# A change to a kernel

A Trainium2 kernel in Tile. Each change is traced through the code before it is run; then its result is given, and at the end why.

## The inputs

From the reference program:

~~~python
D_MODEL = 1024
BATCH = 1
SEQ = 512
DEPTH = 2
GRID_W = 64
CTX_LEN = 256
N_MIXERS = 3
N_MOD = 9
D_FF = 2816
MACARON_W = 0.5
NORM_EPS = 1e-6
NEG_INF = -1e9
DA_HEADS = 8
DA_HEAD_DIM = 64
DA_Q_BLOCK = 128
ROPE_BASE = 10000.0
ROPE_PAIRS = DA_HEAD_DIM // 4
NA_HEADS = 16
NA_HEAD_DIM = D_MODEL // NA_HEADS
NA_ROWS = 8
NA_COLS = 16
RW_HEAD = 64
RW_HEADS = D_MODEL // RW_HEAD
RW_DECAY_LORA = 64
RW_AAA_LORA = 64
RW_GATE_LORA = 160
RW_LN_EPS = 64e-5
kernel_name = 'hybrid_diffattn_natten_rwkv7_dit'
_drawn_inputs = setup_inputs
def setup_inputs(seed: int = 0) -> dict:
    key = jax.random.key(seed)
    ks = iter(jax.random.split(key, 48))
    f32 = jnp.float32
    D, F = D_MODEL, D_FF
    n_a, n_b, n_c = [len(range(m, DEPTH, N_MIXERS)) for m in range(N_MIXERS)]
    def nrm(shape, scale):
        return jax.random.normal(next(ks), shape, f32) * scale
    def gain(shape):
        return 1.0 + nrm(shape, 0.05)
    return {
        'x': nrm((BATCH, SEQ, D), 1.0),
        'c': nrm((BATCH, D), 1.0),
        'ctx': nrm((BATCH, CTX_LEN, D), 1.0),
        'c_ctx': nrm((D,), 1.0),
        'ada_w': nrm((DEPTH, D, N_MOD * D), 0.5 * D ** -0.5),
        'ada_b': nrm((DEPTH, N_MOD * D), 0.02),
        'norm_g': gain((DEPTH, 6, D)),
        'ffn_w_in': nrm((DEPTH, 2, D, 2 * F), D ** -0.5),
        'ffn_w_out': nrm((DEPTH, 2, F, D), F ** -0.5),
        'da_w_in': nrm((n_a, D, 3 * D), D ** -0.5),
        'da_w_out': nrm((n_a, D, D), D ** -0.5),
        'da_lambda': nrm((n_a, 4, DA_HEAD_DIM), 0.1),
        'da_subln_g': gain((n_a, 2 * DA_HEAD_DIM)),
        'na_w_in': nrm((n_b, D, 3 * D), D ** -0.5),
        'na_w_out': nrm((n_b, D, D), D ** -0.5),
        'na_rpb': nrm((n_b, NA_HEADS, 2 * NA_ROWS - 1, 2 * NA_COLS - 1), 0.2),
        'rw_mu': jax.random.uniform(next(ks), (n_c, 6, D), f32),
        'rw_w_in': nrm((n_c, D, 3 * D), D ** -0.5),
        'rw_w_out': nrm((n_c, D, D), D ** -0.5),
        'rw_w0': jax.random.uniform(next(ks), (n_c, 2, D), f32, -6.0, -1.0),
        'rw_w1': nrm((n_c, 2, D, RW_DECAY_LORA), D ** -0.5),
        'rw_w2': nrm((n_c, 2, RW_DECAY_LORA, D), 0.1 * RW_DECAY_LORA ** -0.5),
        'rw_a0': nrm((n_c, 2, D), 0.1),
        'rw_a1': nrm((n_c, 2, D, RW_AAA_LORA), D ** -0.5),
        'rw_a2': nrm((n_c, 2, RW_AAA_LORA, D), RW_AAA_LORA ** -0.5),
        'rw_g1': nrm((n_c, D, RW_GATE_LORA), D ** -0.5),
        'rw_g2': nrm((n_c, RW_GATE_LORA, D), RW_GATE_LORA ** -0.5),
        'rw_k_k': 0.85 + nrm((n_c, D), 0.05),
        'rw_k_a': gain((n_c, D)),
        'rw_r_k': nrm((n_c, RW_HEADS, RW_HEAD), 0.1),
        'rw_ln_g': gain((n_c, D)),
        'rw_ln_b': nrm((n_c, D), 0.02),
    }
def setup_inputs(seed=0):
    import zlib
    import numpy as np
    out = dict(_drawn_inputs(seed))
    spreads = {}
    factors = {'da_subln_g': 3.453, 'na_rpb': 5.283}
    for name, (base, spread) in spreads.items():
        noise = np.random.default_rng([zlib.crc32(name.encode()), seed]).standard_normal(out[name].shape)
        drawn = base * np.exp(spread * noise) if base else spread * noise
        out[name] = __import__('jax').numpy.asarray(drawn.astype(out[name].dtype))
    for name, factor in factors.items():
        out[name] = (out[name] * factor).astype(out[name].dtype)
    return out
~~~

## The kernel

This version passes the check below. Parts that the changes do not touch are left out, as marked.

~~~python
import math
from contextlib import ExitStack, contextmanager
import concourse.bass as bass
import concourse.tile as tile
from concourse import mybir
from concourse.masks import make_identity
from concourse._compat import with_exitstack
STAGE = 0
F32 = mybir.dt.float32
F32R = mybir.dt.float32r
BF16 = mybir.dt.bfloat16
AF = mybir.ActivationFunctionType
ALU = mybir.AluOpType
AX = mybir.AxisListType
PSUM = bass.MemoryType.PSUM
DRAM = bass.MemoryType.DRAM
P = 128
D = 1024
KC = D // P
DFF = 2816
NF = DFF // P
NCTX = 256
NLAT = 512
NTOK = NCTX + NLAT
NT = NTOK // P
# ... lines 26 to 43 left out
    da_subln: bass.AP,
    na_w_in: bass.AP,
    na_w_out: bass.AP,
    rpb_pad: bass.AP,
    rope_cs: bass.AP,
    na_neg: bass.AP,
    out: bass.AP,
):
    nc = tc.nc
    const = ctx.enter_context(tc.tile_pool(name="const", bufs=1))
# ... lines 54 to 60 stand in the diff
    meanmat = const.tile([P, P], F32, name="meanmat")
    nc.vector.memset(meanmat, 1.0 / 128.0)
    mhalf = const.tile([P, 1], F32, name="mhalf")
    nc.vector.memset(mhalf, -0.5)
    epsc = const.tile([P, 1], F32, name="epsc")
    nc.vector.memset(epsc, EPS)
    pick = const.tile([P, 2, 2], F32R, name="pick")
    pick32 = pick.bitcast(F32)
# ... lines 69 to 74 stand in the diff
    odram = [dram.tile([P, NTOK], F32, name=f"od{u}") for u in range(KC)]
    mdram = [[dram.tile([2, D], F32, name=f"md{l}_{m}") for m in range(9)] for l in range(2)]
# ... lines 77 to 85 stand in the diff
        if dst is None:
            hi = wpool.tile(shape, F32R, tag="whi", name=name + "h")
            lo = wpool.tile(shape, F32R, tag="wlo", name=name + "l")
        else:
            hi, lo = dst
        nc.scalar.copy(hi, src)
        nc.vector.tensor_tensor(out=lo, in0=src, in1=hi.bitcast(F32), op=ALU.subtract)
        return hi, lo
    def mm3(ps, lhs, rhs, first=True, last=True):
        for n, (i, j) in enumerate(PASSES):
            nc.tensor.matmul(ps, lhsT=lhs[i], rhs=rhs[j], start=first and n == 0, stop=last and n == 2)
    svec = const.tile([P, 2 * KC], F32, name="svec")
# ... lines 98 to 126 stand in the diff
                w, ada_w[l, k2 * 256 : (k2 + 1) * 256, m * D : (m + 1) * D].rearrange("(k p) n -> p k n", p=P)
# ... lines 128 to 139 stand in the diff
            w = pool.tile([P, D], F32, tag="araw", name=f"ar{l}{m}{k}", bufs=2)
            nc.sync.dma_start(w, ada_w[l, k * P : (k + 1) * P, m * D : (m + 1) * D])
            for j, acc in enumerate(accs):
                if k == 0:
                    nc.vector.tensor_scalar(acc, w, s2[:, j, k : k + 1], None, ALU.mult)
                else:
                    nc.vector.scalar_tensor_tensor(acc, w, s2[:, j, k : k + 1], acc, ALU.mult, ALU.add)
            yield
        hl = []
        for j, acc in enumerate(accs):
            hi = pool.tile([P, D], F32R, tag="ahi", name=f"ahi{j}_{l}{m}")
            nc.scalar.copy(hi, acc)
            lo = pool.tile([P, D], F32R, tag="alo", name=f"alo{j}_{l}{m}")
# ... lines 153 to 158 stand in the diff
            ops = [(j, x) for j, pr in enumerate(hl) for x in pr]
            for n, (j, x) in enumerate(ops):
                nc.tensor.matmul(
                    ps[0:2, :], lhsT=pick[:, j, :], rhs=x[:, hf * 512 : (hf + 1) * 512],
# ... lines 163 to 169 stand in the diff
        for j in kinds:
            r = pool.tile([P, D], F32, tag=f"{tag}{j}", name=f"{tag}{j}_{l}{m}")
            nc.sync.dma_start(r, mdram[l][m][j].partition_broadcast(P))
            got[j] = r
        return got
    def kind(t):
        return 1 if t < 2 else 0
    def rstd_of(pool, src, junk, name):
        ss = pool.tile([P, 1], F32, tag="ss", name=name + "s", bufs=4)
        nc.scalar.activation(junk, src, AF.Square, scale=1.0 / 32.0, accum_out=ss)
        r = pool.tile([P, 1], F32, tag="rs", name=name + "r", bufs=4)
# ... lines 181 to 195 stand in the diff
            tp = tp.rearrange("p (k n) -> p k n", k=n)
            for k in range(n):
                nc.tensor.transpose(tp[:, k, :], un[:, (k0 + k) * P : (k0 + k + 1) * P], ident)
            cs = (slice(None), slice(k0, k0 + n), slice(t * P, (t + 1) * P))
# ... lines 200 to 205 stand in the diff
        return h
    def post_steps(pool, tiles, ys, hs, rows, later, name):
        yns, rs = [], []
        for n, t in enumerate(tiles):
            yn = pool.tile([P, D], F32, tag="yn", name=f"{name}_{t}n", bufs=3)
            rs.append(rstd_of(pool, ys[n], yn, f"{name}_{t}y"))
            yns.append(yn)
# ... lines 213 to 238 stand in the diff
        def add(self, g):
            self.gens.append(g)
        def step(self, n=1):
            for _ in range(n):
                while self.gens:
                    try:
                        next(self.gens[0])
                        break
                    except StopIteration:
                        self.gens.pop(0)
# ... lines 249 to 263 left out
    def sublayer_posts(pool, tiles, ys, hs, l, m_gate, nxt, name, later):
        kinds = sorted({kind(t) for t in tiles})
        grow = rows_for(pool, l, m_gate, kinds, "G")
        if nxt is not None:
            arow = rows_for(pool, nxt[0], nxt[1] + 1, kinds, "A")
            brow = rows_for(pool, nxt[0], nxt[1], kinds, "B")
            rows = {"G": grow, "A": arow, "B": brow}
        else:
            rows = {"G": grow}
        g = post_steps(pool, tiles, ys, hs, rows, later, name)
        next(g)
        if later:
            late.append(g)
        else:
            for _ in g:
                pass
    late = []
    def late_step(n=1):
        for _ in range(n):
            while late:
                if next(late[0], "end") == "end":
# ... lines 285 to 291 stand in the diff
            c0 = tiles[0] * P
            cols = slice(c0, c0 + n)
            nm = f"f{l}{j}{si}"
            ys = [psum_y(f"{nm}y{t}") for t in tiles]
            pend = None
            for f in range(NF):
                if f % 2 == 0:
                    ra = wraw([P, KC, 256], f"{nm}a{f}")
                    nc.sync.dma_start(ra, w_in[:, f * P : f * P + 256].rearrange("(k p) n -> p k n", p=P))
                    rb = wraw([P, KC, 256], f"{nm}b{f}")
# ... lines 302 to 311 left out
                sa = pool.tile([P, 3 * P], F32, tag="sa", name=f"{nm}sa{f}")
                nc.scalar.activation(sa[:, 0:n], pa[:, 0:n], AF.Silu)
                pb = psum_g(f"{nm}pb{f}")
                for k in range(KC):
                    mm3(pb[:, 0:n], [w[:, k, :] for w in wb], (uhi[:, k, cols], ulo[:, k, cols]), k == 0, k == KC - 1)
                h = pool.tile([P, 3 * P], F32, tag="hf", name=f"{nm}h{f}")
                nc.vector.tensor_tensor(out=h[:, 0:n], in0=pb[:, 0:n], in1=sa[:, 0:n], op=ALU.mult)
                hh = pool.tile([P, 3 * P], F32R, tag="hh", name=f"{nm}hh{f}")
                hl = pool.tile([P, 3 * P], F32R, tag="hl", name=f"{nm}hl{f}")
                split(h[:, 0:n], None, "", (hh[:, 0:n], hl[:, 0:n]))
                late_step()
                wo = split(ro[:, e, :], [P, D], f"{nm}wo{f}")
                if pend is not None:
                    accumulate(ys, tiles, pend[0], pend[1], pend[2] == 0, False)
# ... lines 326 to 332 stand in the diff
            sublayer_posts(pool, tiles, ys, hs, l, 6 * j + 2, nxt, nm, si + 1 < len(sets) or more)
        work.drain()
    def outproj(pool, l, w_out, sets, nxt, more=False):
        for si, tiles in enumerate(sets):
            n = len(tiles) * P
# ... lines 338 to 345 stand in the diff
                wo = split(ro[:, u % 2, :], [P, D], f"{nm}w{u}")
                o = pool.tile([P, 3 * P], F32, tag="hf", name=f"{nm}o{u}")
                nc.sync.dma_start(o[:, 0:n], odram[u][:, cols])
                hh = pool.tile([P, 3 * P], F32R, tag="hh", name=f"{nm}hh{u}")
                hl = pool.tile([P, 3 * P], F32R, tag="hl", name=f"{nm}hl{u}")
                split(o[:, 0:n], None, "", (hh[:, 0:n], hl[:, 0:n]))
                accumulate(ys, tiles, (hh, hl), wo, u == 0, u == KC - 1)
                late_step(2)
            sublayer_posts(pool, tiles, ys, hs, l, 5, nxt, nm, si + 1 < len(sets) or more)
    def raw_cols(w, c0, nm):
# ... lines 356 to 358 left out
    def v_steps(pool, w, p2, nm, got):
        raw = raw_cols(w, 2 * D + p2 * 256, f"{nm}rv{p2}")
        parts = [split(raw[:, 4 * q : 4 * q + 4, :], [P, 4, 256], f"{nm}wv{p2}{q}") for q in range(2)]
# ... lines 362 to 364 left out
        for tt in range(NT // 2):
            ps = psum_g(f"{nm}pv{p2}{tt}").rearrange("p (j n) -> p j n", j=2)
# ... lines 367 to 380 left out
    def project(wp, lo, n, nm, evac):
        ps = psum_g(nm)
# ... lines 383 to 388 left out
    def pump(gen, n):
        for _ in range(n):
            if next(gen, "end") == "end":
                return
    def attend(nslot, qk, vs, scores, values, rate, pattern):
        def stream():
            v = iter(())
            for u in range(1, 8):
                if u % 2 == 1 and u < 7:
                    v = vs((u + 1) // 2)
                g = qk(u)
                for x in pattern:
                    src = v if x == "V" else g
                    if next(src, "end") != "end":
                        yield u
                for src in [g] + ([v] if u % 2 == 0 else []):
                    for _ in src:
                        yield u
                yield -u
        filler = stream()
        ready = [0]
        def fill(n, need=0):
            while n > 0 or ready[0] < need:
                x = next(filler, None)
                if x is None:
                    return
                if x < 0:
                    ready[0] = -x
                n -= x > 0
        g, v = qk(0), vs(0)
        for x in pattern:
# ... lines 420 to 443 stand in the diff
        nc.sync.dma_start(lv, da_lambda.rearrange("a d -> (a d)").partition_broadcast(P).rearrange("p (a d) -> p a d", a=4))
        lp = pool.tile([P, 2, 64], F32, name="lp", bufs=1)
        lv2 = lv.rearrange("p (b c) d -> p b c d", c=2)
        nc.vector.tensor_tensor(out=lp, in0=lv2[:, :, 0, :], in1=lv2[:, :, 1, :], op=ALU.mult)
# ... lines 448 to 454 stand in the diff
        def roped(wp, scale, u, x, got):
            nm = f"da{x}{u}"
            hi = pool.tile([P, NTOK], F32R, tag=f"{x}h", name=nm + "h", bufs=2)
            lo = pool.tile([P, NTOK], F32R, tag=f"{x}l", name=nm + "l", bufs=2)
            got[x] = (hi, lo)
            def plain(ps):
                c = slice(0, NCTX)
                nc.scalar.activation(hi[:, c], ps, AF.Copy, scale=scale)
                nc.vector.scalar_tensor_tensor(lo[:, c], ps, scale, hi[:, c].bitcast(F32), ALU.mult, ALU.subtract)
            def rotated(ps):
# ... lines 465 to 475 left out
        raws = {}
        made = [dict() for _ in range(8)]
        def qk(u):
            e = u % 2
            if e == 0:
                for n, x in enumerate("qk"):
                    raws[x] = raw_cols(w, n * D + u * P, f"dar{x}{u}")
            for x, scale in (("q", 0.125), ("k", 1.0)):
                wp = split(raws[x][:, :, e * P : (e + 1) * P], [P, KC, P], f"daw{x}{u}")
                yield from roped(wp, scale, u, x, made[u])
# ... lines 486 to 536 stand in the diff
            sq, oo = made[u]["sq"], made[u]["oo"]
            vc = slice((u % 2) * P, (u % 2 + 1) * P)
            av = psum_g(f"av{u}{qp}")[:, 0:256]
            for kt in range(nkt):
                mm3(av, [x[:, kt, vc] for x in made[u]["v"]], [x[:, kt, :] for x in pt], kt == 0, kt == nkt - 1)
            cols = slice(qp * 256, (qp + 1) * 256)
            nc.scalar.activation(sq[:, cols], av, AF.Square)
# ... lines 544 to 557 stand in the diff
        nc.sync.dma_start(neg, na_neg)
        first = (0, 0, 1, 2)
        count = (2, 3, 3, 2)
        masks = (0, 2, 2, 5)
        cover = ((0, 256), (0, 384), (128, 384), (256, 256))
        def plain(wp, scale, u, x, regions, got):
            nm = f"na{x}{u}"
            hi = pool.tile([P, NTOK], F32R, tag=f"{x}h", name=nm + "h", bufs=2)
            lo = pool.tile([P, NTOK], F32R, tag=f"{x}l", name=nm + "l", bufs=2)
            got[x] = (hi, lo)
# ... lines 568 to 574 left out
        made = [dict() for _ in range(8)]
        def qk(u):
# ... lines 577 to 583 left out
        def vs(p2):
            yield from v_steps(pool, w, p2, "na", made[2 * p2])
            made[2 * p2 + 1]["v"] = made[2 * p2]["v"]
        def bias_of(head):
            bp = pool.tile([P, 265], F32, tag="bp", name=f"bp{head}", bufs=2)
            nc.sync.dma_start(bp, rpb_pad[head])
            bias = pool.tile([P, 7, P], F32, tag="bias", name=f"bias{head}", bufs=2)
            for m, dl in enumerate((0, 1, -1, 0, 1, -1, 0)):
                base = bp[:, 16 * (dl + 1) : 16 * (dl + 1) + 1]
                view = bass.AP(tensor=base.tensor, offset=base.offset, ap=[list(base.ap[0]), [31, 8], [1, 16]])
                nc.gpsimd.tensor_tensor(
                    out=bias[:, m, :].rearrange("p (a b) -> p a b", a=8), in0=view,
                    in1=neg[:, m, :].rearrange("p (a b) -> p a b", a=8), op=ALU.add,
# ... lines 597 to 660 stand in the diff
            for kt in range(6):
                c0, n = (0, NLAT) if kt < 2 else cover[kt - 2]
                mm3(av[:, c0 : c0 + n], [x[:, kt, vc] for x in made[u]["v"]],
                    [x[:, kt, c0 : c0 + n] for x in pt], kt == 0, kt == 5)
            if j == 0:
                made[u]["oo"] = pool.tile([P, NLAT], F32, tag="oo", name=f"oo{u}", bufs=2)
            rows = slice(64 * j, 64 * j + 64)
# ... lines 668 to 674 stand in the diff
            work.add(mods_steps(pool, l, m, both))
# ... lines 676 to 700 stand in the diff
        for t in range(from_t, NT):
# ... lines 702 to 721 stand in the diff
            if stage > 2:
                mods(mp, 0, (8,))
                mods(mp, 1, (0, 1))
                ffn(mp, 0, 1, full, (1, 0) if stage > 3 else None, work, stage > 3)
            if stage > 3:
# ... lines 727 to 733 stand in the diff
            if stage == 5:
                for t in range(2):
                    h = load_h(mp, t, hdram[t], f"fin{t}")
                    nc.sync.dma_start(out[t * P : (t + 1) * P, :], h)
            if stage > 5:
                mods(mp, 1, (8,), both=False)
                ffn(mp, 1, 1, lat, None, work)
def kernel(**inputs):
    import numpy as np
# ... lines 743 to 745 left out
    x, ctx = np.asarray(inputs["x"]), np.asarray(inputs["ctx"])
    lat = x.reshape(8, 4, 16, D).transpose(1, 0, 2, 3).reshape(NLAT, D)
    hin = np.concatenate([ctx.reshape(NCTX, D), lat], axis=0)
# ... lines 749 to 753 left out
    row = (n % P) // 16
# ... lines 755 to 762 left out
    for m, (b, dl) in enumerate(((0, 0), (0, 1), (1, -1), (1, 0), (1, 1), (3, -1), (3, 0))):
        qc = 16 * b + qci
        kc = 16 * (b + dl) + qci
        st = np.clip(qc - 8, 0, 48)
# ... lines 767 to 781 left out
    args = [
        nc.dram_tensor(k, a.shape, mybir.dt.from_np(a.dtype), kind="ExternalInput").ap() for k, a in arrays.items()
    ]
    n_out = NTOK if STAGE else NLAT
    args.append(nc.dram_tensor("out_0", (n_out, D), F32, kind="ExternalOutput").ap())
# ... lines 787 to 795 left out
~~~

## The check

Each version is built for the chip and then run in the instruction-level simulator with its race detector on. The run must end, and the outputs must be finite and agree with the reference within bounds. A version can fail by a data race, a semaphore race, a deadlock, NaN or inf, wrong values, a read of memory that it has not written, or a refusal by the build. The simulator fills memory that was never written with NaN and refuses most reads of bytes that still belong to an earlier tile. Tile gives a tile its slot at its first write; tiles of one tag take their slots in the order in which the code first writes them, while other ready work may be reordered; a deadlock over slots is found when the kernel is built. The race detector takes semaphore waits and drains, with what follows from them, as order. Queue order serves between TensorE's matmuls and transposes, except in the row-tile case below; on another engine it does not order a compute instruction's write after an earlier compute instruction's read, whatever the distance. It also counts as data races, when nothing orders them, two engines on one PSUM bank and 32-partition quadrant, reads included; two matmuls from different row tiles of one tiling mode into one bank and quadrant; and two Pool instructions in which different Q7 cores both read or both write the same 16 partitions, the cores being counted from each operand's start partition. A wait on an engine's compute instruction covers its earlier compute instructions. Most reads of SBUF or PSUM bytes last written under another tensor's name are refused, padding included.

## Change 1, to the kernel above

~~~diff
--- before.py
+++ after.py
@@ -54,7 +54,7 @@
     wpool = ctx.enter_context(tc.tile_pool(name="wpool", bufs=3))
     upool = ctx.enter_context(tc.tile_pool(name="upool", bufs=1))
     psg = ctx.enter_context(tc.tile_pool(name="psg", bufs=2, space=PSUM))
-    big = {}
+    psy = ctx.enter_context(tc.tile_pool(name="psy", bufs=3, space=PSUM))
     dram = ctx.enter_context(tc.tile_pool(name="dram", bufs=1, space=DRAM))
     ident = const.tile([P, P], F32, name="ident")
     make_identity(nc, ident)
@@ -69,6 +69,12 @@
     nc.vector.memset(pick32, 0.0)
     nc.vector.memset(pick32[:, 0, 0:1], 1.0)
     nc.vector.memset(pick32[:, 1, 1:2], 1.0)
+    sel = const.tile([4, 2, P], F32, name="sel")
+    for j in range(2):
+        nc.vector.tensor_tensor(
+            out=sel[:, j, :], in0=ident[0:4, j : j + 1].to_broadcast([4, P]),
+            in1=ident[0:4, j + 2 : j + 3].to_broadcast([4, P]), op=ALU.add,
+        )
     uhi = upool.tile([P, KC, NTOK], F32R, name="uhi")
     ulo = upool.tile([P, KC, NTOK], F32R, name="ulo")
     hdram = [dram.tile([P, D], F32, name=f"hd{t}") for t in range(NT)]
@@ -77,9 +83,7 @@
     def psum_g(name):
         return psg.tile([P, 512], F32, tag="g", name=name)
     def psum_y(name):
-        return big["y"].tile([P, 2 * 512], F32, tag="y", name=name)
-    def psum_s(name):
-        return big["s"].tile([P, 3 * 512], F32, tag="s", name=name)
+        return psy.tile([P, 2 * 512], F32, tag="y", name=name)
     def wraw(shape, name):
         return wpool.tile(shape, F32, tag="raw", name=name)
     def split(src, shape, name, dst=None):
@@ -98,29 +102,40 @@
     nc.sync.dma_start(svec, cvec)
     nc.scalar.activation(svec, svec, AF.Silu)
     s2 = svec.rearrange("p (j k) -> p j k", j=2)
+    s4 = const.tile([P, 2, 4, KC], F32R, name="s4")
+    nc.vector.memset(s4.bitcast(F32), 0.0)
+    split(s2, None, "", (s4[:, 0, 0:2, :], s4[:, 0, 2:4, :]))
+    nc.scalar.copy(s4[:, 1, 0:2, :], s2)
     finished = set()
     g_index = {0: 0, 1: 0, 2: 1, 3: 2, 4: 2, 5: 3, 6: 4, 7: 4, 8: 5}
-    def mod_finish(pool, l, m, ps2):
-        sb = pool.tile([2, D], F32, tag="mrow", name=f"mrow{l}{m}")
-        bb = pool.tile([2, D], F32, tag="mb", name=f"mb{l}{m}")
-        nc.sync.dma_start(bb, ada_b[l, m * D : (m + 1) * D].partition_broadcast(2))
-        gg = None
-        if m % 3:
-            gg = pool.tile([2, D], F32, tag="mg", name=f"mg{l}{m}")
-            nc.sync.dma_start(gg, norm_g[l, g_index[m]].partition_broadcast(2))
+    def mod_combine(pool, l, m, ps2, bb, gg):
+        n = bb.shape[0]
+        sb = pool.tile([n, D], F32, tag="mrow", name=f"mrow{l}{m}")
         for hf in range(2):
             c = slice(hf * 512, hf * 512 + 512)
             nc.vector.tensor_tensor(out=sb[:, c], in0=ps2[hf], in1=bb[:, c], op=ALU.add)
             if m % 3 == 1:
-                nc.vector.scalar_tensor_tensor(sb[:, c], sb[:, c], 1.0, gg[:, c], ALU.add, ALU.mult)
+                nc.vector.tensor_tensor(out=sb[:, c], in0=sb[:, c], in1=gg[:, c], op=ALU.mult)
             elif m % 3 == 2:
                 wt = 1.0 if m == 5 else 0.5
                 nc.vector.scalar_tensor_tensor(sb[:, c], sb[:, c], wt, gg[:, c], ALU.mult, ALU.mult)
-        nc.sync.dma_start(mdram[l][m], sb)
-        finished.add((l, m))
+        return sb
+    def mod_rows(pool, l, m, n):
+        bb = pool.tile([n, D], F32, tag="mb", name=f"mb{l}{m}")
+        if n > 2:
+            nc.vector.memset(bb, 0.0)
+        nc.sync.dma_start(bb[0:2, :], ada_b[l, m * D : (m + 1) * D].partition_broadcast(2))
+        if m % 3 == 1:
+            nc.vector.tensor_scalar(bb[0:2, :], bb[0:2, :], 1.0, None, ALU.add)
+        gg = None
+        if m % 3:
+            gg = pool.tile([n, D], F32, tag="mg", name=f"mg{l}{m}")
+            nc.sync.dma_start(gg, norm_g[l, g_index[m]].partition_broadcast(n))
+        return bb, gg
     def mods_direct(pool, l, m):
+        bb, gg = mod_rows(pool, l, m, 4)
         pss = psum_y(f"md{l}{m}")
-        ps2 = [pss[0:2, 0:512], pss[0:2, 512:1024]]
+        ps2 = [pss[0:4, 0:512], pss[0:4, 512:1024]]
         for k2 in range(KC // 2):
             w = wraw([P, 2, D], f"aw{l}{m}{k2}")
             nc.sync.dma_start(
@@ -128,12 +143,22 @@
             )
             for kk in range(2):
                 k = 2 * k2 + kk
+                wh, wl = split(w[:, kk, :], [P, D], f"as{l}{m}{k}")
                 for hf in range(2):
-                    nc.tensor.matmul(
-                        ps2[hf], lhsT=s2[:, :, k], rhs=w[:, kk, hf * 512 : (hf + 1) * 512],
-                        start=k == 0, stop=k == KC - 1,
-                    )
-        mod_finish(pool, l, m, ps2)
+                    c = slice(hf * 512, (hf + 1) * 512)
+                    nc.tensor.matmul(ps2[hf], lhsT=s4[:, 0, :, k], rhs=wh[:, c], start=k == 0, stop=False)
+                    nc.tensor.matmul(ps2[hf], lhsT=s4[:, 1, :, k], rhs=wl[:, c], start=False, stop=k == KC - 1)
+        yield
+        sb = mod_combine(pool, l, m, ps2, bb, gg)
+        got = {}
+        for j in range(2):
+            ps = psum_y(f"mb{l}{m}{j}")
+            r = pool.tile([P, D], F32, tag=f"{'BA'[m]}{j}", name=f"row{l}{m}{j}")
+            for c in (slice(0, 512), slice(512, 1024)):
+                nc.tensor.matmul(ps[:, c], lhsT=sel[:, j, :], rhs=sb[:, c], start=True, stop=True)
+            nc.scalar.copy(r, ps)
+            got[j] = r
+        yield got
     def mods_steps(pool, l, m, both):
         accs = [pool.tile([P, D], F32, tag=f"acc{j}", name=f"acc{j}_{l}{m}") for j in range(2 if both else 1)]
         for k in range(KC):
@@ -153,6 +178,8 @@
             nc.gpsimd.tensor_tensor(out=lo, in0=acc, in1=hi.bitcast(F32), op=ALU.subtract)
             hl.append((hi, lo))
             yield
+        yield
+        yield
         ps2 = []
         for hf in range(2):
             ps = psum_g(f"am{l}{m}{hf}")
@@ -163,7 +190,8 @@
                     start=n == 0, stop=n == len(ops) - 1,
                 )
             ps2.append(ps[0:2, :])
-        mod_finish(pool, l, m, ps2)
+        nc.sync.dma_start(mdram[l][m], mod_combine(pool, l, m, ps2, *mod_rows(pool, l, m, 2)))
+        finished.add((l, m))
         yield
     def rows_for(pool, l, m, kinds, tag):
         got = {}
@@ -181,15 +209,8 @@
         nc.gpsimd.tensor_scalar(r, ss, 1.0, EPS, ALU.mult, ALU.add)
         nc.gpsimd.tensor_tensor(out=r, in0=r, in1=mhalf, op=ALU.pow)
         return r
-    def u_steps(pool, t, h, un, ps, arow, brow, name):
-        r = rstd_of(pool, h, un, name)
-        nc.vector.scalar_tensor_tensor(un, h, r, arow, ALU.mult, ALU.mult)
-        nc.gpsimd.tensor_tensor(out=un, in0=un, in1=brow, op=ALU.add)
-        yield
-        if ps is not None:
-            parts = [(ps, 0, KC)]
-        else:
-            parts = [(None, 0, 4), (None, 4, 4)]
+    def to_uT(t, un, ps, name):
+        parts = [(ps, 0, KC)] if ps is not None else [(None, 0, 4), (None, 4, 4)]
         for tp, k0, n in parts:
             if tp is None:
                 tp = psum_g(f"{name}t{k0}")
@@ -200,6 +221,19 @@
             nc.scalar.copy(uhi[cs], tp)
             nc.vector.tensor_tensor(out=ulo[cs], in0=tp, in1=uhi[cs].bitcast(F32), op=ALU.subtract)
             yield
+    def u_rows(pool, tiles, hs, uns, rows, pss, name):
+        rs = []
+        n_t = len(tiles)
+        for n in range(n_t + 2):
+            if n < n_t:
+                rs.append(rstd_of(pool, hs[n], uns[n], f"{name}_{tiles[n]}"))
+            if 0 < n <= n_t:
+                un = uns[n - 1]
+                nc.vector.scalar_tensor_tensor(un, hs[n - 1], rs[n - 1], rows["A"][kind(tiles[n - 1])], ALU.mult, ALU.mult)
+                nc.vector.tensor_tensor(out=un, in0=un, in1=rows["B"][kind(tiles[n - 1])], op=ALU.add)
+            yield
+            if n > 1:
+                yield from to_uT(tiles[n - 2], uns[n - 2], pss[n - 2], f"{name}_{tiles[n - 2]}")
     def load_h(pool, t, src, name):
         h = pool.tile([P, D], F32, tag="h", name=name, bufs=3)
         nc.sync.dma_start(h, src)
@@ -213,26 +247,16 @@
         for n, t in enumerate(tiles):
             nc.vector.scalar_tensor_tensor(yns[n], ys[n], rs[n], rows["G"][kind(t)], ALU.mult, ALU.mult)
         yield
-        gens = []
         for n, t in enumerate(tiles):
-            nc.gpsimd.tensor_tensor(out=hs[n], in0=hs[n], in1=yns[n], op=ALU.add)
+            nc.vector.tensor_tensor(out=hs[n], in0=hs[n], in1=yns[n], op=ALU.add)
             if "A" not in rows:
                 dst = out[(t - 2) * P : (t - 1) * P, :] if STAGE == 0 else out[t * P : (t + 1) * P, :]
                 nc.sync.dma_start(dst, hs[n])
             else:
                 nc.sync.dma_start(hdram[t], hs[n])
-                g = u_steps(
-                    pool, t, hs[n], yns[n], None if later else ys[n], rows["A"][kind(t)], rows["B"][kind(t)], f"{name}_{t}"
-                )
-                next(g)
-                gens.append(g)
-            yield
-            if n > 0 and gens:
-                for _ in gens.pop(0):
-                    yield
-        for g in gens:
-            for _ in g:
-                yield
+        yield
+        if "A" in rows:
+            yield from u_rows(pool, tiles, hs, yns, rows, [None] * len(tiles) if later else ys, name)
     class Work:
         def __init__(self):
             self.gens = []
@@ -285,7 +309,7 @@
                     late.pop(0)
                 else:
                     break
-    def ffn(pool, l, j, sets, nxt, work, more=False):
+    def ffn(pool, l, j, sets, nxt, work, more=False, h_in=False):
         w_in, w_out = ffn_w_in[l, j], ffn_w_out[l, j]
         for si, tiles in enumerate(sets):
             n = len(tiles) * P
@@ -326,7 +350,9 @@
                 pend = ((hh, hl), wo, f)
                 work.step(2 if si == 0 else 1)
                 if f == NF // 2:
-                    hs = [load_h(pool, t, hdram[t], f"{nm}hl{t}") for t in tiles]
+                    hs = [
+                        load_h(pool, t, hin[t * P : (t + 1) * P, :] if h_in else hdram[t], f"{nm}hl{t}") for t in tiles
+                    ]
             accumulate(ys, tiles, pend[0], pend[1], False, True)
             need = {(l, 6 * j + 2)} | ({nxt, (nxt[0], nxt[1] + 1)} if nxt is not None else set())
             work.until(need)
@@ -338,8 +364,9 @@
             cols = slice(tiles[0] * P, tiles[0] * P + n)
             nm = f"o{l}{si}"
             ys = [psum_y(f"{nm}y{t}") for t in tiles]
-            hs = [load_h(pool, t, hdram[t], f"{nm}hl{t}") for t in tiles]
             for u in range(KC):
+                if u == 4:
+                    hs = [load_h(pool, t, hdram[t], f"{nm}hl{t}") for t in tiles]
                 if u % 2 == 0:
                     ro = wraw([P, 2, D], f"{nm}r{u}")
                     nc.sync.dma_start(ro, w_out[u * P : u * P + 256, :].rearrange("(j p) n -> p j n", p=P))
@@ -420,24 +447,25 @@
             next(v if x == "V" else g, None)
         pump(v, 99)
         pump(g, 99)
-        held = None
+        held = tail = iter(())
         for u in range(8):
             fill(0, u)
             for sl in range(nslot):
                 st = scores(u, sl)
                 fill((rate[sl] + 1) // 2)
-                if held is not None:
-                    next(held, None)
+                pump(held, 1)
+                pump(tail, 9)
                 fill(rate[sl] // 2)
-                if held is not None:
-                    pump(held, 9)
-                held = values(u, sl, *st)
+                pump(held, 1)
+                tail, held = held, values(u, sl, *st)
+        pump(held, 1)
+        pump(tail, 9)
         pump(held, 9)
     def diff_attention(pool):
         w = da_w_in
         cs = pool.tile([P, 2, NLAT], F32, name="rope", bufs=1)
         nc.sync.dma_start(cs, rope_cs)
-        gsub = pool.tile([P, 1], F32, name="gsub", bufs=1)
+        gsub = const.tile([P, 1], F32, name="gsub")
         nc.sync.dma_start(gsub, da_subln.rearrange("(p o) -> p o", o=1))
         nc.vector.tensor_scalar(gsub, gsub, 1.0 - LAM_INIT, None, ALU.mult)
         lv = pool.tile([P, 4, 64], F32, name="lv", bufs=1)
@@ -448,7 +476,7 @@
         ls = pool.tile([P, 2], F32, name="ls", bufs=1)
         nc.vector.reduce_sum(ls, lp, axis=AX.X)
         nc.scalar.activation(ls, ls, AF.Exp)
-        lam = pool.tile([P, 2], F32, name="lam", bufs=1)
+        lam = const.tile([P, 2], F32, name="lam")
         nc.vector.memset(lam[:, 0:1], 1.0)
         nc.vector.tensor_tensor(out=lam[:, 1:2], in0=ls[:, 1:2], in1=ls[:, 0:1], op=ALU.subtract)
         nc.vector.tensor_scalar(lam[:, 1:2], lam[:, 1:2], -LAM_INIT, None, ALU.add)
@@ -486,51 +514,58 @@
         def vs(p2):
             yield from v_steps(pool, w, p2, "da", made[2 * p2])
             made[2 * p2 + 1]["v"] = made[2 * p2]["v"]
-        def scores(u, qp):
+        def scores(u, sl):
             q, k = made[u]["q"], made[u]["k"]
-            nm = f"da{u}{qp}"
+            nm = f"da{u}{sl}"
+            tiles = (0, 1) if sl == 0 else (sl + 1,)
+            nk = NCTX if sl == 0 else NTOK
+            parts = ((0, 256, 0),) if sl == 0 else ((0, 512, NCTX), (512, 256, 0))
             z = pool.tile([P, 2, 2], F32, tag="z", name=nm + "z", bufs=3)
             neg = pool.tile([P, 2, 2], F32, tag="neg", name=nm + "n", bufs=3)
-            if qp == 0:
-                nk, at = NCTX, (0, 256)
-                parts = ((0, 0, 256, 0), (1, 256, 256, 0))
-            else:
-                nk, at = NTOK, (0, 768)
-                parts = ((0, 0, 512, NCTX), (0, 512, 256, 0), (1, 768, 256, 0), (1, 1024, 512, NCTX))
-            pss = [psum_s(nm + f"s{j}") for j in range(2)]
+            pss = [psum_y(nm + f"s{j}") for j in range(2)]
             ex = {}
             for j in range(2):
                 rows = slice(64 * j, 64 * j + 64)
-                for i, o, width, kc in parts:
-                    qc = slice((2 * qp + i) * P, (2 * qp + i + 1) * P)
-                    mm3(pss[j][:, o : o + width], [x[rows, qc] for x in q], [x[rows, kc : kc + width] for x in k])
-                for i in range(2):
-                    src = pss[j][:, at[i] : at[i] + nk]
+                for i, t in enumerate(tiles):
+                    for o, width, kc in parts:
+                        o += i * nk
+                        mm3(pss[j][:, o : o + width], [x[rows, t * P : (t + 1) * P] for x in q],
+                            [x[rows, kc : kc + width] for x in k])
+                for i in range(len(tiles)):
+                    src = pss[j][:, i * nk : (i + 1) * nk]
                     nc.vector.reduce_max(neg[:, i, j : j + 1], src, axis=AX.X, negate=True)
                     ex[i, j] = pool.tile([P, NTOK], F32, tag="ex", name=nm + f"e{i}{j}", bufs=6)
                     nc.scalar.activation(
                         ex[i, j][:, 0:nk], src, AF.Exp, bias=neg[:, i, j : j + 1], accum_out=z[:, i, j : j + 1]
                     )
             ps_out = []
-            for i in range(2):
+            for i in range(len(tiles)):
                 nc.vector.reciprocal(z[:, i, :], z[:, i, :])
                 nc.vector.tensor_tensor(out=z[:, i, :], in0=z[:, i, :], in1=lam, op=ALU.mult)
                 p0, p1 = ex[i, 0][:, 0:nk], ex[i, 1][:, 0:nk]
                 nc.vector.tensor_scalar(p0, p0, z[:, i, 0:1], None, ALU.mult)
                 nc.vector.scalar_tensor_tensor(p0, p1, z[:, i, 1:2], p0, ALU.mult, ALU.add)
                 ps_out.append(p0)
-            return pss[1], ps_out, nk // P
-        def values(u, qp, ps, p, nkt):
-            pt = [pool.tile([P, 6, 256], F32R, tag=f"pt{x}", name=f"pt{x}{u}{qp}", bufs=2) for x in range(2)]
-            for i in range(2):
+            return pss[1], ps_out
+        def values(u, sl, ps, p):
+            qp = (sl + 1) // 2
+            nkt = 2 if sl == 0 else 6
+            if sl in (0, 1, 3):
+                made[u]["pt"] = [
+                    pool.tile([P, 6, 256], F32R, tag=f"pt{x}", name=f"pt{x}{u}{qp}", bufs=2) for x in range(2)
+                ]
+            pt = made[u]["pt"]
+            for i in range(len(p)):
+                h = i if sl == 0 else (sl - 1) % 2
                 tp = ps[:, i * nkt * P : (i + 1) * nkt * P].rearrange("p (b n) -> p b n", b=nkt)
                 for b in range(nkt):
-                    kt = (b + 2) % 6 if nkt == 6 and i == 0 else b
-                    nc.tensor.transpose(tp[:, kt, :], p[i][:, b * P : (b + 1) * P], ident)
-                d = [x[:, 0:nkt, i * P : (i + 1) * P] for x in pt]
+                    nc.tensor.transpose(tp[:, (b + 2) % 6 if sl else b, :], p[i][:, b * P : (b + 1) * P], ident)
+                d = [x[:, 0:nkt, h * P : (h + 1) * P] for x in pt]
                 nc.scalar.copy(d[0], tp)
                 nc.vector.tensor_tensor(out=d[1], in0=tp, in1=d[0].bitcast(F32), op=ALU.subtract)
             yield
+            if sl in (1, 3):
+                return
             if qp == 0:
                 made[u]["sq"] = pool.tile([P, NTOK], F32, tag="sq", name=f"sq{u}", bufs=1)
                 made[u]["oo"] = pool.tile([P, NTOK], F32, tag="oo", name=f"oo{u}", bufs=1)
@@ -544,14 +579,15 @@
             nc.scalar.activation(oo[:, cols], av, AF.Copy, scale=gsub)
             if qp < 2:
                 return
-            ms = psum_s(f"ms{u}")
+            yield
             for c in (slice(0, 512), slice(512, 768)):
-                nc.tensor.matmul(ms[:, c], lhsT=meanmat, rhs=sq[:, c], start=True, stop=True)
-            nc.scalar.activation(sq, ms[:, 0:NTOK], AF.Ln, bias=epsc)
+                ms = psum_g(f"ms{u}{c.start}")[:, 0 : c.stop - c.start]
+                nc.tensor.matmul(ms, lhsT=meanmat, rhs=sq[:, c], start=True, stop=True)
+                nc.scalar.activation(sq[:, c], ms, AF.Ln, bias=epsc)
             nc.scalar.activation(sq, sq, AF.Exp, scale=-0.5)
             nc.vector.tensor_tensor(out=oo, in0=oo, in1=sq, op=ALU.mult)
             nc.sync.dma_start(odram[u], oo)
-        attend(3, qk, vs, scores, values, (1, 4, 4), "VqqqVkkkV")
+        attend(5, qk, vs, scores, values, (1, 2, 2, 2, 2), "VqqqVkkkV")
     def neighbourhood(pool):
         w = na_w_in
         neg = pool.tile([P, 7, P], F32, name="nneg", bufs=1)
@@ -597,64 +633,52 @@
                 )
             return bias
         def scores(u, sl):
-            j, half = divmod(sl, 2)
+            j, b = divmod(sl, 4)
             head = 2 * u + j
             q, k = made[u]["q"], made[u]["k"]
             rows = slice(64 * j, 64 * j + 64)
-            if half == 0:
+            if b == 0:
                 made[u]["bias"] = bias_of(head)
             bias = made[u]["bias"]
-            nm = f"na{head}{half}"
-            ps = psum_s(nm + "s")
-            ex = pool.tile([P, 2, 640], F32, tag="ex", name=nm + "e", bufs=2)
-            m2 = pool.tile([P, 4], F32, tag="m2", name=nm + "m", bufs=3)
-            for i in range(2):
-                b = 2 * half + i
-                nl = count[b] * P
-                qc = slice(NCTX + b * P, NCTX + (b + 1) * P)
-                lo, cx = (512 - nl, 512) if i == 0 else (1024, 768)
-                mm3(ps[:, lo : lo + nl], [x[rows, qc] for x in q],
-                    [x[rows, NCTX + first[b] * P : NCTX + first[b] * P + nl] for x in k])
-                mm3(ps[:, cx : cx + 256], [x[rows, qc] for x in q], [x[rows, 0:256] for x in k])
-            out_p = []
-            for i in range(2):
-                b = 2 * half + i
-                nl = count[b] * P
-                lo, c0 = (512 - nl, 512 - nl) if i == 0 else (1024, 768)
-                nc.vector.tensor_tensor(
-                    out=ps[:, lo : lo + nl], in0=ps[:, lo : lo + nl],
-                    in1=bias[:, masks[b] : masks[b] + count[b], :].rearrange("p a b -> p (a b)"), op=ALU.add,
-                )
-                src = ps[:, c0 : c0 + nl + 256]
-                nc.vector.reduce_max(m2[:, 2 * i : 2 * i + 1], src, axis=AX.X, negate=True)
-                e = ex[:, i, 0 : nl + 256]
-                nc.scalar.activation(e, src, AF.Exp, bias=m2[:, 2 * i : 2 * i + 1], accum_out=m2[:, 2 * i + 1 : 2 * i + 2])
-                nc.vector.reciprocal(m2[:, 2 * i + 1 : 2 * i + 2], m2[:, 2 * i + 1 : 2 * i + 2])
-                nc.vector.tensor_scalar(e, e, m2[:, 2 * i + 1 : 2 * i + 2], None, ALU.mult)
-                keys = list(range(2 + first[b], 2 + first[b] + count[b]))
-                out_p.append((e, keys + [0, 1] if i == 0 else [0, 1] + keys))
-            return ps, out_p
-        def values(u, sl, ps, out_p):
-            j, half = divmod(sl, 2)
+            nm = f"na{head}{b}"
+            ps = psum_y(nm + "s")
+            ex = pool.tile([P, 640], F32, tag="ex", name=nm + "e", bufs=4)
+            m2 = pool.tile([P, 2], F32, tag="m2", name=nm + "m", bufs=4)
+            nl = count[b] * P
+            qc = slice(NCTX + b * P, NCTX + (b + 1) * P)
+            kc = NCTX + first[b] * P
+            mm3(ps[:, 512 - nl : 512], [x[rows, qc] for x in q], [x[rows, kc : kc + nl] for x in k])
+            mm3(ps[:, 512:768], [x[rows, qc] for x in q], [x[rows, 0:256] for x in k])
+            nc.vector.tensor_tensor(
+                out=ps[:, 512 - nl : 512], in0=ps[:, 512 - nl : 512],
+                in1=bias[:, masks[b] : masks[b] + count[b], :].rearrange("p a b -> p (a b)"), op=ALU.add,
+            )
+            src = ps[:, 512 - nl : 768]
+            nc.vector.reduce_max(m2[:, 0:1], src, axis=AX.X, negate=True)
+            e = ex[:, 0 : nl + 256]
+            nc.scalar.activation(e, src, AF.Exp, bias=m2[:, 0:1], accum_out=m2[:, 1:2])
+            nc.vector.reciprocal(m2[:, 1:2], m2[:, 1:2])
+            nc.vector.tensor_scalar(e, e, m2[:, 1:2], None, ALU.mult)
+            return ps, e
+        def values(u, sl, ps, e):
+            j, b = divmod(sl, 4)
             head = 2 * u + j
-            if half == 0:
+            if b == 0:
                 made[u]["pt"] = [
                     pool.tile([P, 6, NLAT], F32R, tag=f"npt{x}", name=f"npt{x}{head}", bufs=1) for x in range(2)
                 ]
             pt = made[u]["pt"]
-            for i, (e, keys) in enumerate(out_p):
-                b = 2 * half + i
-                qo = slice(b * P, (b + 1) * P)
-                groups = [(0, count[b]), (count[b], 2)] if i == 0 else [(0, 2), (2, count[b])]
-                for g0, gn in groups:
-                    tp = ps[:, i * 768 + g0 * P : i * 768 + (g0 + gn) * P].rearrange("p (b n) -> p b n", b=gn)
-                    for n in range(gn):
-                        nc.tensor.transpose(tp[:, n, :], e[:, (g0 + n) * P : (g0 + n + 1) * P], ident)
-                    d = [x[:, keys[g0] : keys[g0] + gn, qo] for x in pt]
-                    nc.scalar.copy(d[0], tp)
-                    nc.vector.tensor_tensor(out=d[1], in0=tp, in1=d[0].bitcast(F32), op=ALU.subtract)
+            qo = slice(b * P, (b + 1) * P)
+            nb = count[b]
+            tp = ps[:, 0 : (nb + 2) * P].rearrange("p (b n) -> p b n", b=nb + 2)
+            for n in range(nb + 2):
+                nc.tensor.transpose(tp[:, n, :], e[:, n * P : (n + 1) * P], ident)
+            for g0, gn, key in ((0, nb, 2 + first[b]), (nb, 2, 0)):
+                d = [x[:, key : key + gn, qo] for x in pt]
+                nc.scalar.copy(d[0], tp[:, g0 : g0 + gn, :])
+                nc.vector.tensor_tensor(out=d[1], in0=tp[:, g0 : g0 + gn, :], in1=d[0].bitcast(F32), op=ALU.subtract)
             yield
-            if half == 0:
+            if b < 3:
                 return
             vc = slice((u % 2) * P, (u % 2 + 1) * P)
             av = psum_g(f"nav{head}")
@@ -668,7 +692,7 @@
             nc.scalar.copy(made[u]["oo"][rows, :], av[rows, :])
             if j == 1:
                 nc.sync.dma_start(odram[u][:, NCTX:NTOK], made[u]["oo"])
-        attend(4, qk, vs, scores, values, (2, 2, 2, 2), "VqqVkkkV")
+        attend(8, qk, vs, scores, values, (1,) * 8, "VqqVkkkV")
     work = Work()
     def mods(pool, l, ms, both=True):
         for m in ms:
@@ -676,25 +700,23 @@
     @contextmanager
     def main_pool(name):
         with (
-            tc.tile_pool(name=name, bufs=1, reuse_waits="tile") as a,
-            tc.tile_pool(name=name + "d", bufs=2, reuse_waits="tile") as b,
-            tc.tile_pool(name=name + "y", bufs=3, space=PSUM, reuse_waits="tile") as y,
+            tc.tile_pool(name=name + "f", bufs=2, reuse_waits="tile") as front,
+            tc.tile_pool(name=name + "a", bufs=1, reuse_waits="tile") as ada,
+            tc.tile_pool(name=name + "b", bufs=3, reuse_waits="tile") as back,
+            tc.tile_pool(name=name + "r", bufs=1, reuse_waits="tile") as rows,
         ):
-            big["y"] = y
+            homes = {}
+            for pool, tags in (
+                (front, ("hf", "hh", "hl", "sa")),
+                (ada, ("acc0", "acc1", "ahi", "alo", "mrow", "mb", "mg", "araw")),
+                (back, ("h", "yn", "ss", "rs")),
+                (rows, ("G0", "G1", "A0", "A1", "B0", "B1")),
+            ):
+                homes.update({t: pool for t in tags})
             class Pool:
-                single = ("acc", "ahi", "alo", "mrow", "mb", "mg", "G", "A", "B")
                 def tile(self, shape, dt, tag=None, name=None, bufs=None):
-                    one = any(tag.startswith(s) for s in self.single)
-                    return (a if one else b).tile(shape, dt, tag=tag, name=name, **({"bufs": bufs} if bufs else {}))
+                    return homes[tag].tile(shape, dt, tag=tag, name=name, **({"bufs": bufs} if bufs else {}))
             yield Pool()
-    @contextmanager
-    def attention_pool(name):
-        with (
-            tc.tile_pool(name=name, bufs=2, reuse_waits="tile") as a,
-            tc.tile_pool(name=name + "s", bufs=2, space=PSUM, reuse_waits="tile") as b,
-        ):
-            big["s"] = b
-            yield a
     full = ((0, 1, 2), (3, 4, 5))
     lat = ((2, 3), (4, 5))
     def finish_stage(pool, from_t=0):
@@ -702,20 +724,25 @@
             pass
     stage = STAGE or 6
     with main_pool("m0") as mp:
-        mods_direct(mp, 0, 0)
-        mods_direct(mp, 0, 1)
-        arow = rows_for(mp, 0, 1, (0, 1), "A")
-        brow = rows_for(mp, 0, 0, (0, 1), "B")
-        for t in range(NT):
-            h = load_h(mp, t, hin[t * P : (t + 1) * P, :], f"in{t}")
-            nc.sync.dma_start(hdram[t], h)
-            un = mp.tile([P, D], F32, tag="yn", name=f"un{t}", bufs=3)
-            for _ in u_steps(mp, t, h, un, psum_y(f"iny{t}"), arow[kind(t)], brow[kind(t)], f"in{t}"):
-                pass
+        first = full[0]
+        hs = [load_h(mp, t, hin[t * P : (t + 1) * P, :], f"in{t}") for t in first]
+        gb, ga = mods_direct(mp, 0, 0), mods_direct(mp, 0, 1)
+        next(gb)
+        next(ga)
+        rows = {"A": next(ga), "B": next(gb)}
+        uns = [mp.tile([P, D], F32, tag="yn", name=f"un{t}") for t in first]
+        for _ in u_rows(mp, first, hs, uns, rows, [psum_y(f"iny{t}") for t in first], "in"):
+            pass
+        def second():
+            hs = [load_h(mp, t, hin[t * P : (t + 1) * P, :], f"in{t}") for t in full[1]]
+            uns = [mp.tile([P, D], F32, tag="yn", name=f"un{t}") for t in full[1]]
+            yield
+            yield from u_rows(mp, full[1], hs, uns, rows, [None] * 3, "in")
+        late.append(second())
         mods(mp, 0, (2, 3, 4, 5, 6, 7))
-        ffn(mp, 0, 0, full, (0, 3) if stage > 1 else None, work)
+        ffn(mp, 0, 0, full, (0, 3) if stage > 1 else None, work, h_in=True)
     if stage > 1:
-        with attention_pool("at0") as ap:
+        with tc.tile_pool(name="at0", bufs=2, reuse_waits="tile") as ap:
             diff_attention(ap)
         with main_pool("m1") as mp:
             outproj(mp, 0, da_w_out, full, (0, 6) if stage > 2 else None, stage > 2)
@@ -727,7 +754,7 @@
                 mods(mp, 1, (2, 3, 4, 5, 6, 7))
                 ffn(mp, 1, 0, full, (1, 3) if stage > 4 else None, work)
     if stage > 4:
-        with attention_pool("at1") as ap:
+        with tc.tile_pool(name="at1", bufs=2, reuse_waits="tile") as ap:
             neighbourhood(ap)
         with main_pool("m2") as mp:
             outproj(mp, 1, na_w_out, lat, (1, 6) if stage > 5 else None, stage > 5)
~~~

### Trace

1. Hunks in order.
   - `psy` (bufs 3, two banks per tile) replaces the scoped PSUM pools.
   - `sel` [4,2,P] is new and is built from `ident`.
   - `psum_y` moves to `psy`, and `psum_s` goes.
   - `s4` [P,2,4,KC] F32R is new.
   - `mod_finish` becomes `mod_combine` (tag mrow) and `mod_rows` (tags mb, mg).
   - `mods_direct` becomes a generator with split weights and a broadcast through `sel`.
   - `mods_steps` gains two yields and does its own DMA to `mdram`.
   - `u_steps` becomes `to_uT` and `u_rows`.
   - `post_steps` uses VectorE adds and `u_rows`.
   - `ffn` gets `h_in`; `outproj` loads h at u == 4.
   - `attend` keeps a `held` and a `tail`.
   - `gsub` and `lam` move to `const`.
   - Differential attention has 5 slots, neighbourhood attention has 8.
   - `main_pool` is four pools: f (2), a (1), b (3), r (1).
   - The opening block interleaves `gb` and `ga` and defers `second()`.

2. PSUM budget. `psg` holds 2 x 1 bank and `psy` 3 x 2 banks, 8 in all, which is exactly the 8 banks of a partition that the Trainium skill's PSUM page gives. No other PSUM pool remains in the printed lines. It fits.

3. Does `sel` pick the right rows? `sel[:, j, :]` is `ident[0:4, j]` plus `ident[0:4, j+2]`, so the column is 1 at k = j and k = j+2. With `lhsT=sel[:, j, :]` and `rhs=sb[:, c]`, every output partition gets sb[j] + sb[j+2]. Both operands start at partition 0 with K = 4. The arithmetic is right.

4. `s4`: slot 0 holds hi in rows 0:2 and lo in rows 2:4; slot 1 holds hi in 0:2 and zeros from the memset in 2:4. Rows 0:2 of `ps2` become hi·wh + hi·wl and rows 2:4 become lo·wh. `bb` rows 2:4 are zeroed by `nc.vector.memset(bb, 0.0)` and rows 0:2 then loaded. For m = 1, bias + 1 goes in rows 0:2 and the gain multiplies all four, so the sum of rows j and j+2 is (x + b + 1)·g. Each half is a bank of its own, and `start=k == 0` falls on the first matmul there. Values hold.

5. The opening order, slot by slot. `main_pool` sends "mrow", "mb" and "mg" to `ada`, whose pool has `bufs=1`; neither `mod_rows` nor `mod_combine` passes `bufs`. Each of these tags therefore has one slot.
   - `next(gb)`: `bb, gg = mod_rows(pool, l, m, 4)` for m = 0. Call its tile mb0. The memset is its first write and takes the only mb slot. The matmuls follow, then the first `yield`. Nothing has yet read mb0.
   - `next(ga)`: `mod_rows` for m = 1. Its memset is the first write of mb1, and needs the mb slot.
   - `rows = {"A": next(ga), "B": next(gb)}`: Python evaluates A first. `mod_combine` for m = 1 makes mrow1 and writes it with `in0=ps2[hf], in1=bb[:, c]`, reading mb1. Then `mod_combine` for m = 0 makes mrow0 and writes it, reading mb0.

6. Can mb1 get its slot? mb0 is released only after its last accessor, the hf = 1 add in `mod_combine` for m = 0. That add comes after mb1's memset in the code. Could the scheduler run it earlier as other ready work? It depends on mb0 and on the m = 0 matmuls, both available, so its inputs alone would allow that. Its output decides: it writes mrow0, a tile of tag mrow.

7. The order of tag mrow. In the code mrow1 is written first, by `next(ga)`, and mrow0 second, by `next(gb)`. First writes of one tag keep code order, so mrow0 cannot be written before mrow1. The first write of mrow1 is the add that reads mb1. The chain is:
   - mb1's memset waits for mb0's release;
   - mb0's release waits for the add into mrow0;
   - the add into mrow0 waits for mrow1's first write, and for mrow1's release as well, since the slot is single;
   - the first write of mrow1 waits for mb1.
   The chain closes on itself, and no link depends on timing.

8. Could another home or another order open it? `homes` is filled once per tag, and "mb" and "mrow" appear only in the `ada` tuple. `gb` is bound to m = 0 and `ga` to m = 1. The `yield` in `mods_direct` stands after the `k2` loop and before `mod_combine`, so no read of mb0 comes before mb1's first write. "mg" has only one user here, m = 1. The cycle stands on the printed lines.

9. PSUM in the same stretch: md00 and md01 hold two `psy` slots. The `mb01{j}` tiles of `ga` take the third and then a freed one, md01 being released by its combine. No second cycle comes from there.

10. Differential attention: `scores` takes two psy tiles while `pss[1]` of the previous slot is still held, 3 in all. `pump(held, 1)` then transposes out of that one. For sl = 0, two blocks of 256 fit in 1024 columns; for sl > 0, 768 columns fit. `h` gives 0,1 for sl 1,2 and 0,1 for sl 3,4, so both halves of `pt` are written before `av` reads them. This place is sound.

11. Neighbourhood attention: tag npt has one slot. The values of b = 3 get their second part, the `av` matmuls, in the second `pump(held, 1)` of the iteration. The next head's `npt` is first written in the iteration after that. Release precedes need.

12. `second()` yields 1 + 5 + 6 = 12 times. `late_step()` runs at least once per f, so f = 0..11 spends them all before `load_h` at f == 11 asks for h slots; tiles 3..5 are read for the last time by then. For set 1, `uhi` and `ulo` are written in time.

13. Forecast. The one fault found is the cycle among tags mb and mrow in the opening block, with `bufs=1` for each. It is certain on every schedule, and slot deadlocks are found when the kernel is built, ahead of any simulated value or race. A deadlock is expected.

Verdict before the run: it deadlocks (chance of passing: 5 in 100).

### Result

The version deadlocked.

~~~text
DeadlockException: Deadlock detected!
Tile mb01_226 (needed by I-227, InstMemset from kernel.py::126) is waiting for a slot of tag 'mb' of pool 'm0a' (bufs=1); all of that tag's slots are held by mb00_150.
Tile in3_428 (needed by I-429, InstDMACopy from kernel.py::239) is waiting for a slot of tag 'h' of pool 'm0b' (bufs=3); all of that tag's slots are held by in0_144, in1_146, in2_148.
Tile f000wa1h_493 (needed by I-495, InstTensorCopy from kernel.py::95) is waiting for a slot of tag 'whi' of pool 'wpool' (bufs=3); all of that tag's slots are held by f000wa0h_399, f000wb0h_437, f000wo0h_479.
Tile f000a2_603 (needed by I-604, InstDMACopy from kernel.py::324) is waiting for a slot of tag 'raw' of pool 'wpool' (bufs=3); all of that tag's slots are held by f000a0_393, f000b0_395, f000o0_397.
Tile mg02_1141 (needed by I-1142, InstDMACopy from kernel.py::133) is waiting for a slot of tag 'mg' of pool 'm0a' (bufs=1); all of that tag's slots are held by mg01_230.
Tile ahi1_02_929 (needed by I-930, InstTensorCopy from kernel.py::176) is waiting for a slot of tag 'ahi' of pool 'm0a' (bufs=1); all of that tag's slots are held by ahi0_02_925.
Tile acc1_03_1150 (needed by I-1154, InstTensorScalarPtr from kernel.py::169) is waiting for a slot of tag 'acc1' of pool 'm0a' (bufs=1); all of that tag's slots are held by acc1_02_484.
Tile ar032_1247 (needed by I-1248, InstDMACopy from kernel.py::166) is waiting for a slot of tag 'araw' of pool 'm0a' (bufs=2); all of that tag's slots are held by ar030_1151, ar031_1243.
If the tiles on a line above must be live at the same time, raise bufs= for their tag or give some of them another tag.
  line 814, in kernel: with tile.TileContext(nc) as tc:
~~~

## Trying a fix

Steps 5 to 7 found this cycle: the first line, mb01_226 wanting the one mb slot of m0a held by mb00_150, is their chain. Drawing "A" before "B" set it off; drawing "B" first lets mrow0 lead its tag and needs no extra SBUF.

~~~diff
--- before.py
+++ after.py
@@ -730,5 +730,5 @@
         next(gb)
         next(ga)
-        rows = {"A": next(ga), "B": next(gb)}
+        rows = {"B": next(gb), "A": next(ga)}
         uns = [mp.tile([P, D], F32, tag="yn", name=f"un{t}") for t in first]
         for _ in u_rows(mp, first, hs, uns, rows, [psum_y(f"iny{t}") for t in first], "in"):
~~~

The add into mrow0 now needs only mb0 and its matmuls, so mb0 is released, mb1 is filled and mrow1 follows. In psy the broadcast of m = 0 takes the third slot and then that of md00. Every space total stays. The remaining waits in the message, such as in3 and mg02, end with that chain. The risk is a later race or value fault that the deadlock hid. Chance of passing: 77 in 100.

The patched version passed the check.

The run confirms that drawing "B" before "A" is enough to end the deadlock and that the rest of the change passes; the patched version was not run on a chip. It cures the fault and keeps both generators. One wait stays, as in the kernel before the change: with one mb slot, the bias rows of m = 1 cannot load before the m = 0 combine has read its own. No other printed place needs mending.

## Why change 1 failed

The rule that decides it is that tiles of one tag are first written in code order, as the check's text states; a dict literal's evaluation order therefore fixes which `mrow` comes first, and a one-slot tag cannot be refilled before its last reader has run. In the kernel before the change, `mods_direct` was no generator, and `mod_finish` ended each m before the next began.

On a chip. The build stops while the instructions are being ordered, so no program exists and nothing reaches a chip.

The trace in hindsight. The forecast was right, and by the real cause. Steps 5 to 7 decided it: one `mb` slot, "Python evaluates A first", and the first-write order of `mrow`. The message shows the wait on the `mb` slot but does not print the `mrow` link; that the patched version passes with only the evaluation order changed bears the link out.

Recounted: 2 + 3 x 2 = 8 banks; `second()` yields 1 + 5 + 6 = 12 times, and NF // 2 = 11, so f = 0 to 11 gives at least 12 calls. The verdict rested on no left-out line.

The trace named no second fault, and the run showed none. One detail of step 10 is wrong: the transposes read `p[i]` and write into the held `psy` tile, and the copies then read it out; its slot count does not depend on this. The patched version keeps the attention code of steps 10 and 11, and it passed.

To carry over. When a helper becomes a generator and several of them are interleaved over tags with too few slots for all of them, list each tag's first writes and last uses in resume order, dict-literal evaluation order included, and look for a last use that waits, directly or through another tag's order, for the very tile that wants the slot.
